# A change to a kernel

A Trainium2 kernel in Tile. Each change is traced through the code before it is run; then its result is given, and at the end why.

## The inputs

From the reference program:

~~~python
D_MODEL = 2048
BATCH = 1
SEQ = 256
DEPTH = 1
CHUNK = 64
Q_BLOCK = 128
N_MEM = 256
EPS = 1e-6
ROPE_THETA = 500000.0
FOX_HEADS = 8
FOX_DIM = 128
FOX_W = FOX_HEADS * FOX_DIM
DIFF_HEADS = 4
DIFF_QK_DIM = 64
DIFF_V_DIM = 2 * DIFF_QK_DIM
DIFF_QK_W = DIFF_HEADS * 2 * DIFF_QK_DIM
DIFF_V_W = DIFF_HEADS * DIFF_V_DIM
ROPE_DIM = DIFF_QK_DIM // 4
MEM_HEADS = 4
MEM_DIM = 128
MEM_W = MEM_HEADS * MEM_DIM
D_FF = 5632
IN_SIZES = (FOX_W, FOX_W, FOX_W, FOX_HEADS, DIFF_QK_W, DIFF_QK_W, DIFF_V_W, MEM_W)
D_IN = sum(IN_SIZES)
kernel_name = 'hybrid_gated_fox_diffattn_macaron_block'
_drawn_inputs = setup_inputs
def setup_inputs(seed: int = 0) -> dict:
    key = jax.random.key(seed)
    ks = iter(jax.random.split(key, 48))
    L = DEPTH
    def nrm(shape, fan_in):
        return jax.random.normal(next(ks), shape, jnp.float32) * fan_in ** -0.5
    def gain(n):
        return 1.0 + 0.05 * jax.random.normal(next(ks), (L, n), jnp.float32)
    return {
        'x': jax.random.normal(next(ks), (BATCH, SEQ, D_MODEL), jnp.float32),
        'mem': jax.random.normal(next(ks), (BATCH, N_MEM, D_MODEL), jnp.float32),
        'ffn1_pre_g': gain(D_MODEL),
        'ffn1_w_gate': nrm((L, D_MODEL, D_FF), D_MODEL),
        'ffn1_w_up': nrm((L, D_MODEL, D_FF), D_MODEL),
        'ffn1_w_down': nrm((L, D_FF, D_MODEL), D_FF),
        'ffn1_post_g': gain(D_MODEL),
        'mix_pre_g': gain(D_MODEL),
        'w_in': nrm((L, D_MODEL, D_IN), D_MODEL),
        'fox_f_bias': jax.random.uniform(next(ks), (L, FOX_HEADS), jnp.float32, 1.0, 4.0),
        'diff_lambda_q1': 0.1 * jax.random.normal(next(ks), (L, DIFF_QK_DIM), jnp.float32),
        'diff_lambda_k1': 0.1 * jax.random.normal(next(ks), (L, DIFF_QK_DIM), jnp.float32),
        'diff_lambda_q2': 0.1 * jax.random.normal(next(ks), (L, DIFF_QK_DIM), jnp.float32),
        'diff_lambda_k2': 0.1 * jax.random.normal(next(ks), (L, DIFF_QK_DIM), jnp.float32),
        'diff_head_g': gain(DIFF_V_DIM),
        'mem_norm_g': gain(D_MODEL),
        'w_mem_kv': nrm((L, D_MODEL, 2 * MEM_W), D_MODEL),
        'w_branch_fox': nrm((L, FOX_W, D_MODEL), FOX_W),
        'w_branch_diff': nrm((L, DIFF_V_W, D_MODEL), DIFF_V_W),
        'w_branch_mem': nrm((L, MEM_W, D_MODEL), MEM_W),
        'w_merge_gate': nrm((L, D_MODEL, 3 * D_MODEL), D_MODEL),
        'b_merge_gate': 0.02 * jax.random.normal(next(ks), (L, 3 * D_MODEL), jnp.float32),
        'w_out': nrm((L, D_MODEL, D_MODEL), D_MODEL),
        'mix_post_g': gain(D_MODEL),
        'ffn2_pre_g': gain(D_MODEL),
        'ffn2_w_gate': nrm((L, D_MODEL, D_FF), D_MODEL),
        'ffn2_w_up': nrm((L, D_MODEL, D_FF), D_MODEL),
        'ffn2_w_down': nrm((L, D_FF, D_MODEL), D_FF),
        'ffn2_post_g': gain(D_MODEL),
    }
def setup_inputs(seed=0):
    import zlib
    import numpy as np
    out = dict(_drawn_inputs(seed))
    spreads = {}
    factors = {'diff_lambda_q1': 200.0,
     'mem_norm_g': 8.0,
     'b_merge_gate': 8.0,
     'ffn2_post_g': 3.466,
     'diff_lambda_q2': 64.0,
     'diff_lambda_k2': 64.0,
     'diff_head_g': 8.0,
     'fox_f_bias': 3.739}
    for name, (base, spread) in spreads.items():
        noise = np.random.default_rng([zlib.crc32(name.encode()), seed]).standard_normal(out[name].shape)
        drawn = base * np.exp(spread * noise) if base else spread * noise
        out[name] = __import__('jax').numpy.asarray(drawn.astype(out[name].dtype))
    for name, factor in factors.items():
        out[name] = (out[name] * factor).astype(out[name].dtype)
    return out
~~~

## The kernel

This version passes the check below. Parts that the changes do not touch are left out, as marked.

~~~python
import math
from contextlib import ExitStack
import concourse.bass as bass
import concourse.tile as tile
from concourse import mybir
from concourse._compat import with_exitstack
F32 = mybir.dt.float32
F32R = mybir.dt.float32r
BF16 = mybir.dt.bfloat16
AF = mybir.ActivationFunctionType
ALU = mybir.AluOpType
AX = mybir.AxisListType
PSUM = bass.MemoryType.PSUM
P = 128
D = 2048
S = 256
KT = D // P
FF = 5632
FT = FF // P
NB = 428
NBS = 448
EPS = 1e-6
LAM_INIT = 0.8 - 0.6 * math.exp(-0.3 * 0)
NEG = -1e30
LINE = 256
OFF = 8
C_G1, C_GM, C_GMEM, C_G2, C_B, C_HG = 0, 16, 32, 48, 64, 112
N_COLS = 113
class Stream:
    def __init__(self, nc, raw_pool, split_pool, n_raw, n_split):
        self.nc = nc
        self.raw_pool, self.split_pool = raw_pool, split_pool
        self.raw_bufs, self.split_bufs = n_raw, n_split
        self.aps, self.plan, self.left = [], [], []
        self.raw, self.split = {}, {}
        self.loaded = self.done = self.pos = self.used = 0
        self.extra_pool = None
    def add(self, name, *aps, extra=()):
        n = len(self.aps)
        self.aps += aps
        self.left += [2] * len(aps)
        for half in range(2):
            for i in range(len(aps)):
                self.plan.append((name, n + i, half, half in extra))
    def new_raw(self):
        t = self.raw_pool.tile([P, D], F32, tag="raw", name="raw")
        self.raw[self.loaded] = t
        self.loaded += 1
        return t, self.aps[self.loaded - 1]
    def load(self):
        first = next((i for i, n in enumerate(self.left) if n), len(self.aps))
        while self.loaded < min(first + self.raw_bufs, len(self.aps)):
            t, ap = self.new_raw()
            self.nc.sync.dma_start(out=t[:, :ap.shape[-1]], in_=ap)
    def ahead(self, most=8):
        for _ in range(most):
            if self.done == len(self.plan):
                break
            _, r, half, extra = self.plan[self.done]
            if extra:
                if self.extra_pool is None:
                    break
                pool, tag = self.extra_pool, "x"
            else:
                if sum(not p[3] for p in self.plan[self.used:self.done]) == self.split_bufs:
                    break
                pool, tag = self.split_pool, ""
            self.load()
            w = self.aps[r].shape[-1] // 4
            off, step = (OFF, NBS) if w == NB else (0, w)
            src = self.raw[r][:, half * 2 * w:(half + 1) * 2 * w].rearrange("p (k n) -> p k n", k=2)
            hi, lo = (pool.tile([P, D // 2], F32R, tag=t + tag, name=t, align_bytes=LINE)[:, off:off + 2 * step]
                      .rearrange("p (k n) -> p k n", k=2)[:, :, 0:w] for t in ("hi", "lo"))
            for i in range(2) if self.done == 0 else (slice(0, 2),):
                self.nc.scalar.copy(out=hi[:, i], in_=src[:, i])
                self.nc.vector.tensor_tensor(out=lo[:, i], in0=src[:, i], in1=hi[:, i].bitcast(F32), op=ALU.subtract)
            self.split[self.done] = (hi, lo)
            self.left[r] -= 1
            if not self.left[r]:
                del self.raw[r]
            self.done += 1
        self.load()
    def take(self, name, n=1):
        j = self.pos
        assert all(p[0] == name for p in self.plan[j:j + n]), (self.plan[j], name)
        self.ahead(j + n - self.done)
        self.pos += n
        return [self.split.pop(i) for i in range(j, j + n)]
    def release(self, n=1):
        self.used += n
        assert self.used <= self.pos
@with_exitstack
def tile_block(ctx, tc, x, mem, f1gu, f1d, wqk, wv, wmkv, wgate, wbr, wout, f2gu, f2d,
               cols, rows, lamv, fbias, cf, cb, rope, out):
    nc = tc.nc
    pers = ctx.enter_context(tc.tile_pool(name="pers", bufs=1, side="right"))
    rawp = ctx.enter_context(tc.tile_pool(name="rawp", bufs=3, side="right"))
    splitp = ctx.enter_context(tc.tile_pool(name="splitp", bufs=4, side="right"))
    small = ctx.enter_context(tc.tile_pool(name="small", bufs=4, side="right"))
    mmp = ctx.enter_context(tc.tile_pool(name="mmp", bufs=4, space=PSUM))
    trp = ctx.enter_context(tc.tile_pool(name="trp", bufs=4, space=PSUM))
    x_sb = pers.tile([P, 2, D], F32, name="x_sb")
    colt = pers.tile([P, N_COLS], F32, name="colt")
    ident = pers.tile([P, P], F32, name="ident")
    mhalf = pers.tile([P, 1], F32, name="mhalf")
# ... lines 106 to 108 left out
    warm = small.tile([P, 1], F32, name="warm", bufs=1)
    nc.scalar.activation(out=warm, in_=mhalf, func=AF.Silu)
    st = Stream(nc, rawp, splitp, 3, 4)
    st.add("gu1", f1gu[0, 0], f1gu[1, 0])
    for m in range(1, FT):
        st.add("gate1", f1gu[0, m])
        st.add("up1", f1gu[1, m])
# ... lines 116 to 129 left out
    for i in range(16):
        st.add("out", wout[i], extra={12: (1,), 13: (0, 1)}.get(i, ()))
    st.add("gu2", f2gu[0, 0], f2gu[1, 0])
    for m in range(1, FT):
        st.add("gate2", f2gu[0, m])
        st.add("up2", f2gu[1, m])
    for i in range(4 * 11):
        st.add("down2", f2d[i])
    class Fillers:
        def __init__(self, gap, most):
            self.gap, self.most, self.now, self.waiting, self.active = gap, most, 0, [], []
        def add(self, steps, delay=0):
            self.waiting.append((self.now + delay, list(steps)))
        def __call__(self, drain=False):
            self.now += 1
# ... lines 145 to 151 left out
            if self.waiting and len(self.active) < self.most and (drain or self.now >= self.waiting[0][0]):
                u = [self.now, self.waiting.pop(0)[1]]
                u[1].pop(0)()
                if u[1]:
                    self.active.append(u)
        def left(self):
            return self.waiting or self.active
    fill = Fillers(3, 2)
    def rows_of(pool, n, off, **kw):
        t = pool.tile([P, n * 2 * S + OFF], F32R, align_bytes=LINE, **kw)
        return t[:, off:off + n * 2 * S].rearrange("p (k s n) -> p k s n", k=n, s=2)
    def mm_a(bank, w, kk, act, k, start, stop):
        hi, lo = w
        i, c = kk // 4, slice(kk % 4 * P, (kk % 4 + 1) * P)
        nc.tensor.matmul(bank, lhsT=hi[:, i, c], rhs=act[:, k].rearrange("p s n -> p (s n)"),
                         start=start, stop=False)
        nc.tensor.matmul(bank[:, 0:S], lhsT=lo[:, i, c], rhs=act[:, k, 0], start=False, stop=stop)
    def new_bank(name):
        return mmp.tile([P, 512], F32, tag="mm", name=name)
    def proj_a(name, act):
        bank = new_bank("mm_a")
        for half in range(2):
            st.ahead()
            w, = st.take(name)
            for kk in range(8):
                k = half * 8 + kk
                mm_a(bank, w, kk, act, k, k == 0, k == KT - 1)
            st.release()
            fill()
        return bank
    def proj_a2(name, act, inserts=()):
        banks = [new_bank("mm_a2") for _ in range(2)]
        inserts = dict(inserts)
        for half in range(2):
            ws = st.take(name, 2)
            for kk in range(8):
                k = half * 8 + kk
                inserts.get(k, lambda: None)()
                for i in range(2):
                    mm_a(banks[i], ws[i], kk, act, k, k == 0, k == KT - 1)
            st.release(2)
        return banks
    def mm_b(bank, piece, w, act, t, k0, start, stop):
        hi, lo = piece
        for kk in range(2):
            xh = act[:, k0 + kk, 0, t * P:(t + 1) * P]
            xl = act[:, k0 + kk, 1, t * P:(t + 1) * P]
            wh, wl = hi[:, kk], lo[:, kk]
            o = bank[:, 0:w]
            nc.tensor.matmul(o, lhsT=xh, rhs=wh, start=start and kk == 0, stop=False)
            nc.tensor.matmul(o, lhsT=xh, rhs=wl, start=False, stop=False)
            nc.tensor.matmul(o, lhsT=xl, rhs=wh, start=False, stop=stop and kk == 1)
    def proj_b(name, act, nk, w, banks=None, start=True, stop=True, lag=0, first_done=None, inserts=()):
        if banks is None:
            banks = [new_bank("mm_b") for _ in range(2)]
        pieces = nk // 2
        for i in range(pieces - lag):
            st.ahead()
            p, = st.take(name)
            for t in range(2):
                mm_b(banks[t], p, w, act, t, 2 * i, start and i == 0, stop and i == pieces - 1)
            st.release()
            fill()
        if lag:
            st.ahead()
            ws = st.take(name, lag)
            inserts = dict(inserts)
            for t in range(2):
                for j in range(lag):
                    i = pieces - lag + j
                    mm_b(banks[t], ws[j], w, act, t, 2 * i, start and i == 0, stop and i == pieces - 1)
                    if t == 1:
                        st.release()
                        inserts.get(j, lambda: None)()
                if t == 0:
                    first_done(banks[0])
        return banks
    def split_to(hi, lo, src, scale=None):
        if scale is None:
            nc.scalar.copy(out=hi, in_=src)
            nc.vector.tensor_tensor(out=lo, in0=src, in1=hi.bitcast(F32), op=ALU.subtract)
        else:
            nc.scalar.activation(out=hi, in_=src, func=AF.Copy, scale=scale)
            nc.vector.scalar_tensor_tensor(out=lo, in0=src, scalar=scale, in1=hi.bitcast(F32),
                                           op0=ALU.mult, op1=ALU.subtract)
    def rsqrt(r, ms):
        nc.gpsimd.tensor_tensor(out=r, in0=ms, in1=mhalf.to_broadcast(list(r.shape)), op=ALU.pow)
    def rstd_of(acc, n, name):
        ms = small.tile([P, 1], F32, tag="ms", name="ms_" + name)
        r = small.tile([P, 1], F32, tag="rstd", name="rstd_" + name, bufs=6)
        nc.vector.reduce_sum(out=ms, in_=acc, axis=AX.X)
        nc.vector.tensor_scalar(out=ms, in0=ms, scalar1=1.0 / n, scalar2=EPS, op0=ALU.mult, op1=ALU.add)
        rsqrt(r, ms)
        return r
    def square_sum(acc, src):
        junk = small.tile([P, 512], BF16, tag="junk", name="junk", bufs=1)
        nc.scalar.activation(out=junk, in_=src, func=AF.Square, accum_out=acc)
    def chunk(src, t, c):
        return src[:, t, 512 * c:512 * (c + 1)]
    def token_rstd(src, t):
        acc = small.tile([P, 4], F32, tag="acc", name="acc")
        for c in range(4):
            square_sum(acc[:, c:c + 1], chunk(src, t, c))
        return rstd_of(acc, D, "tok")
    def transpose_to(dst, src, t, k0, gcol, pool, parts=1):
        tr = trp.tile([P, 4, P], F32, tag="tr", name="tr_h")
        tg = pool.tile([P, 4, P], F32, tag="tg", name="tg", bufs=2)
        for kk in range(4):
            nc.tensor.transpose(tr[:, kk], src[:, kk * P:(kk + 1) * P], ident)
        for kk in range(4):
            nc.scalar.activation(out=tg[:, kk], in_=tr[:, kk], func=AF.Copy, scale=colt[:, gcol + kk:gcol + kk + 1])
        def split():
            n = 4 // parts
            for i in range(0, 4, n):
                hi = dst[:, k0 + i:k0 + i + n, 0, t * P:(t + 1) * P]
                lo = dst[:, k0 + i:k0 + i + n, 1, t * P:(t + 1) * P]
                nc.vector.tensor_copy(out=hi, in_=tg[:, i:i + n])
                nc.vector.tensor_tensor(out=lo, in0=tg[:, i:i + n], in1=hi.bitcast(F32), op=ALU.subtract)
        return split
    def row_of(rs, pool):
        tr = trp.tile([P, 512], F32, tag="tr", name="tr_row")
        for t in range(2):
            nc.tensor.matmul(tr[:, t * P:(t + 1) * P], lhsT=rs[t].to_broadcast([P, P]), rhs=ident,
                             start=True, stop=True)
        row = pool.tile([P, S], F32, name="rrow")
        nc.scalar.copy(out=row, in_=tr[:, 0:S])
        return row
    class PostProj:
        def __init__(self, name, act, nk, row, pool, factor):
            self.name, self.act, self.nk, self.row, self.pool, self.factor = name, act, nk, row, pool, factor
            self.fg = pool.tile([P, 2, D], F32, name="fg")
            self.acc = [small.tile([P, 4], F32, tag="acc", name="accp") for _ in range(2)]
            self.r = [None, None]
            self.base = [None, None]
            self.g = {}
            self.load_g(0)
        def load_g(self, n):
            if n < 4:
                self.g[n] = self.pool.tile([P, 512], F32, tag="g", name="g_row", bufs=1)
                nc.scalar.dma_start(out=self.g[n], in_=rows[self.row:self.row + 1, 512 * n:512 * (n + 1)]
                                    .partition_broadcast(P)[:, 0])
        def gain(self, n, t, bank):
            nc.vector.tensor_tensor(out=chunk(self.fg, t, n), in0=bank, in1=self.g[n], op=ALU.mult)
        def evac(self, n, t, bank):
            self.gain(n, t, bank)
            square_sum(self.acc[t][:, n:n + 1], bank)
        def body(self):
            for n in range(3):
                banks = proj_b(self.name, self.act, self.nk, 512)
                for t in range(2):
                    self.evac(n, t, banks[t])
                self.load_g(n + 1)
            f = self.factor ** -2
            for t in range(2):
                ssq = small.tile([P, 1], F32, tag="ssq", name="ssq_post")
                self.base[t] = small.tile([P, 1], F32, tag="base", name="base")
                nc.vector.reduce_sum(out=ssq, in_=self.acc[t][:, 0:3], axis=AX.X)
                nc.vector.tensor_scalar(out=self.base[t], in0=ssq, scalar1=f / D, scalar2=f * EPS,
                                        op0=ALU.mult, op1=ALU.add)
        def last(self, **kw):
            return proj_b(self.name, self.act, self.nk, 512, **kw)
        def scale(self, t, bank):
            square_sum(self.acc[t][:, 3:4], bank)
            ms = small.tile([P, 1], F32, tag="ms", name="ms_post")
            self.r[t] = small.tile([P, 1], F32, tag="rstd", name="rstd_post", bufs=6)
            nc.vector.scalar_tensor_tensor(out=ms, in0=self.acc[t][:, 3:4], scalar=self.factor ** -2 / D,
                                           in1=self.base[t], op0=ALU.mult, op1=ALU.add)
            rsqrt(self.r[t], ms)
            self.gain(3, t, bank)
        def update(self, t, c):
            xs = chunk(x_sb, t, c)
            nc.vector.scalar_tensor_tensor(out=xs, in0=chunk(self.fg, t, c), scalar=self.r[t], in1=xs,
                                           op0=ALU.mult, op1=ALU.add)
    def lr_sum(dst, bank, tmp_pool, scale=1.0):
        left = tmp_pool.tile([P, S], F32, tag="left", name="left", bufs=2)
        nc.scalar.activation(out=left, in_=bank[:, 0:S], func=AF.Copy, scale=scale)
        if scale == 1.0:
            nc.vector.tensor_tensor(out=dst, in0=bank[:, S:2 * S], in1=left, op=ALU.add)
        else:
            nc.vector.scalar_tensor_tensor(out=dst, in0=bank[:, S:2 * S], scalar=scale, in1=left,
                                           op0=ALU.mult, op1=ALU.add)
    def times_row(dst, row):
        if row is not None:
            nc.vector.tensor_tensor(out=dst, in0=dst, in1=row, op=ALU.mult)
    def ffn_up(idx, hT, stats, setup, inserts=()):
        first = []
        for m in range(FT):
            bu = None
            if m == 0:
                bg, bu = proj_a2(f"gu{idx}", hT, inserts)
                stats()
                first.append(proj_a(f"gate{idx}", hT))
                row, tp, gh = setup()
            else:
                bg = first.pop() if first else proj_a(f"gate{idx}", hT)
            ga = tp.tile([P, S], F32, tag="ga", name="ga", bufs=1)
            lr_sum(ga, bg, tp)
            times_row(ga, row)
            sg = tp.tile([P, S], F32, tag="sg", name="sg", bufs=1)
            nc.scalar.activation(out=sg, in_=ga, func=AF.Silu)
            times_row(sg, row)
            if bu is None:
                bu = proj_a(f"up{idx}", hT)
            up = tp.tile([P, S], F32, tag="ga", name="up", bufs=1)
            lr_sum(up, bu, tp)
            nc.vector.tensor_tensor(out=up, in0=sg, in1=up, op=ALU.mult)
            split_to(gh[:, m, 0], gh[:, m, 1], up)
        return gh
    ya_stack, yb_stack = ExitStack(), ExitStack()
    h1_stack, g1_stack = ExitStack(), ExitStack()
    hpool = h1_stack.enter_context(tc.tile_pool(name="hT1", bufs=1, side="right", reuse_waits="tile"))
    tp1 = h1_stack.enter_context(tc.tile_pool(name="ft1", bufs=1, side="right", reuse_waits="tile"))
    gp1 = g1_stack.enter_context(tc.tile_pool(name="gh1", bufs=1, side="left", reuse_waits="tile"))
    hT1 = rows_of(hpool, KT, OFF, name="hT1")
    gh1 = rows_of(gp1, FT, 0, name="gh1")
    def load_x(c):
        for t in range(2):
            nc.sync.dma_start(out=chunk(x_sb, t, c), in_=x[t * P:(t + 1) * P, 512 * c:512 * (c + 1)])
# ... lines 370 to 378 left out
    def x_in(c):
        for t in range(2):
            transpose_to(hT1, chunk(x_sb, t, c), t, 4 * c, C_G1 + 4 * c, tp1)()
    x_in(0)
    st.ahead(2)
    xr = []
    ffn_up(1, hT1, lambda: xr.extend(token_rstd(x_sb, t) for t in range(2)), lambda: (row_of(xr, hpool), tp1, gh1),
           {1: lambda: x_in(1), 3: lambda: st.ahead(1), 5: lambda: x_in(2), 7: lambda: st.ahead(1),
            8: lambda: x_in(3), 10: lambda: st.ahead(2)})
    h1_stack.close()
    yap = ya_stack.enter_context(tc.tile_pool(name="yap", bufs=1, side="right", reuse_waits="tile"))
    fg_stack = ExitStack()
    fgp = fg_stack.enter_context(tc.tile_pool(name="fg1", bufs=1, side="right", reuse_waits="tile"))
    mha = rows_of(yap, 8, 0, tag="y", name="mha")
    macc = [small.tile([P, 4], F32, name=f"macc{t}", bufs=1) for t in range(2)]
    order = [(c, t) for c in range(4) for t in range(2)]
    mem_c = {}
    def mem_load(i):
        if i < 8:
            c, t = order[i]
            mem_c[i] = fgp.tile([P, 512], F32, tag="mc", name="mem_c", bufs=2)
            nc.scalar.dma_start(out=mem_c[i], in_=mem[t * P:(t + 1) * P, 512 * c:512 * (c + 1)])
    def mem_turn(i, dst):
        c, t = order[i]
        m = mem_c.pop(i)
        transpose_to(dst, m, t, 4 * (c % 2), C_GMEM + 4 * c, fgp)()
        square_sum(macc[t][:, c:c + 1], m)
        mem_load(i + 2)
    post1 = PostProj("down1", gh1, FT, 0, fgp, 0.5)
    mem_load(0)
    mem_load(1)
    for i in range(4):
        fill.add([lambda: None] * 2 + [lambda i=i: mem_turn(i, mha)])
    post1.body()
    banks = post1.last()
    for t in range(2):
        post1.scale(t, banks[t])
# ... lines 416 to 418 left out
    h2p = h2_stack.enter_context(tc.tile_pool(name="h2p", bufs=1, side="left", reuse_waits="tile"))
    ybp = yb_stack.enter_context(tc.tile_pool(name="ybp", bufs=1, side="left", reuse_waits="tile"))
    h2T = rows_of(h2p, KT, OFF, tag="h", name="h2T")
    mhb = rows_of(ybp, 8, 0, tag="y", name="mhb")
    def x1_update(i):
        if i < 8:
            post1.update(order[i][1], order[i][0])
    def x1_step(i):
        c, t = order[i]
        x1_update(i + 1)
        transpose_to(h2T, chunk(x_sb, t, c), t, 4 * c, C_GM + 4 * c, fgp)()
    for i in range(4):
        fill.add([lambda i=i: (x1_update(0) if i == 0 else None, mem_turn(4 + i, mhb))])
        fill.add([lambda i=i: x1_step(i)])
    for i in range(4, 8):
        fill.add([lambda i=i: x1_step(i)])
# ... lines 435 to 441 left out
    zp = mix.enter_context(tc.tile_pool(name="zp", bufs=2, side="right", reuse_waits="tile"))
    at_stack = ExitStack()
    ap = at_stack.enter_context(tc.tile_pool(name="ap", bufs=1, side="left", reuse_waits="tile"))
    wk = at_stack.enter_context(tc.tile_pool(name="wk", bufs=2, side="left", reuse_waits="tile"))
    mem_k = ap.tile([P, 4, S], F32, name="mem_k")
    mem_v = ap.tile([P, 2, 512], F32, name="mem_v")
    mk = [wk.tile([P, 512], F32, tag="dqk", name="mk", bufs=4) for _ in range(2)]
# ... lines 449 to 453 left out
        fill.add([lambda t=t: hr.append(token_rstd(x_sb, t))])
# ... lines 455 to 457 left out
    def memk_transpose(hp):
        tr = trp.tile([P, 2, 2, P], F32, tag="tr", name="tr_mk")
        for hh in range(2):
            for t in range(2):
                o = (2 * hp + hh) * P
                nc.tensor.transpose(tr[:, hh, t], mk[t][:, o:o + P], ident)
        nc.scalar.copy(out=mem_k[:, 2 * hp:2 * hp + 2].rearrange("p h n -> p (h n)"),
                       in_=tr.rearrange("p h t n -> p (h t n)"))
    for hp in range(2):
        fill.add([lambda hp=hp: memk_transpose(hp)])
    vv = ap.tile([P, 2, 1536], F32, name="vv")
    zf = ap.tile([P, 2, 8], F32, name="zf")
    qkd = ap.tile([P, 8, S], F32, name="qkd")
    cbt = ap.tile([P, 3 * P + 16], BF16, name="cbt")
# ... lines 472 to 477 left out
    ropet = ap.tile([P, 2, 2, 8], F32, name="ropet")
    nc.scalar.dma_start(out=ropet, in_=rope)
    lamw = wk.tile([P, 512], F32, tag="pt", name="lamw")
    lamt = lamw[:, 0:256].rearrange("p (a n) -> p a n", a=4)
    nc.scalar.dma_start(out=lamt, in_=lamv.partition_broadcast(P))
    fbt = ap.tile([P, 8], F32, name="fbt")
    nc.scalar.dma_start(out=fbt, in_=fbias.partition_broadcast(P)[:, 0])
    lam = ap.tile([P, 1], F32, name="lam")
    def lambda_of():
        lt = lamw[:, 256:384].rearrange("p (a n) -> p a n", a=2)
        ld = wk.tile([P, 2], F32, tag="ld", name="ld", bufs=1)
        le = wk.tile([P, 2], F32, tag="le", name="le", bufs=1)
        for i in range(2):
            nc.vector.tensor_tensor(out=lt[:, i], in0=lamt[:, 2 * i], in1=lamt[:, 2 * i + 1], op=ALU.mult)
        nc.vector.reduce_sum(out=ld, in_=lt, axis=AX.X)
        nc.scalar.activation(out=le, in_=ld, func=AF.Exp)
        nc.vector.tensor_tensor(out=lam, in0=le[:, 0:1], in1=le[:, 1:2], op=ALU.subtract)
        nc.vector.tensor_scalar(out=lam, in0=lam, scalar1=LAM_INIT, scalar2=None, op0=ALU.add)
    dqk = [wk.tile([P, 512], F32, tag="dqk", name="dqk", bufs=4) for _ in range(4)]
# ... lines 497 to 501 left out
    def rope_apply(i):
        for t in range(2):
# ... lines 504 to 508 left out
            tw = wk.tile([P, 512], F32, tag="pt", name="rp")
# ... lines 510 to 514 left out
    def rope_transpose(i, hp):
        tr = trp.tile([P, 2, 2, P], F32, tag="tr", name="tr_d")
        for hh in range(2):
            for t in range(2):
                o = (2 * hp + hh) * P
                nc.tensor.transpose(tr[:, hh, t], dqk[2 * i + t][:, o:o + P], ident)
        dst = qkd[:, 4 * i + 2 * hp:4 * i + 2 * hp + 2].rearrange("p h n -> p (h n)")
        src = tr.rearrange("p h t n -> p (h t n)")
        if i == 0:
            nc.vector.tensor_scalar(out=dst, in0=src, scalar1=0.125, scalar2=None, op0=ALU.mult)
        else:
            nc.scalar.copy(out=dst, in_=src)
    f3 = ap.tile([96, S], BF16, name="f3")
    def forget_gate():
        d = {}
        def s1():
            utt = wk.tile([P, 512], F32, tag="pt", name="utt")
            nc.scalar.dma_start(out=utt, in_=cf[:, P:P + 2 * S])
            z = wk.tile([P, 2, 8], F32, tag="fz0", name="fz", bufs=1)
            a1 = wk.tile([P, 2, 8], F32, tag="fz1", name="fa", bufs=1)
            u = wk.tile([P, 2, 8], F32, tag="fz2", name="fu", bufs=1)
            w = wk.tile([P, 2, 8], F32, tag="fz3", name="fw", bufs=1)
            lw = wk.tile([P, 2, 8], F32, tag="fz4", name="flw", bufs=1)
# ... lines 538 to 548 left out
            lf = wk.tile([P, 2, 96], F32, tag="lf", name="lf", bufs=1)
# ... lines 550 to 553 left out
        def s2():
            ps = trp.tile([P, 512], F32, tag="tr", name="fps")
            for t in range(2):
                nc.tensor.matmul(ps[0:96, 0:S], lhsT=d["lf"][:, t], rhs=d["ut"][:, t], start=(t == 0), stop=(t == 1))
            ff = wk.tile([P, S], F32, tag="e", name="ff", bufs=6)[0:96]
            nc.vector.tensor_copy(out=ff, in_=ps[0:96, 0:S])
            pb = wk.tile([96, S], BF16, tag="fb", name="fb", bufs=1)
            for r in range(3):
                nc.vector.tensor_copy(out=pb, in_=ff)
                nc.vector.tensor_copy(out=f3[32 * r:32 * r + 32], in_=pb[32 * r:32 * r + 32])
                if r < 2:
                    nc.vector.tensor_tensor(out=ff, in0=ff, in1=pb, op=ALU.subtract)
# ... lines 566 to 568 left out
    def softmax_stats(s_aps, tag="e", bufs=6):
        nm = small.tile([P, 2], F32, tag="nm", name="nm")
        sm = small.tile([P, 2], F32, tag="sm", name="sm")
        r = small.tile([P, 2], F32, tag="sr", name="sr")
# ... lines 573 to 575 left out
        for t in range(2):
            e = wk.tile([P, S], F32, tag=tag, name="e", bufs=bufs)[:, 0:s_aps[t].shape[-1]]
# ... lines 578 to 581 left out
    def softmax(s_aps):
        es, rs = softmax_stats(s_aps)
        for e, r in zip(es, rs):
            nc.vector.tensor_scalar(out=e, in0=e, scalar1=r, scalar2=None, op0=ALU.mult)
        return es
    def causal_pt(ps):
        tr = trp.tile([P, 3, P], F32, tag="tr", name="tr_p")
        nc.tensor.transpose(tr[:, 0], ps[0][:, 0:P], ident)
        nc.tensor.transpose(tr[:, 1], ps[1][:, 0:P], ident)
        nc.tensor.transpose(tr[:, 2], ps[1][:, P:S], ident)
        pt = wk.tile([P, 512], F32, tag="pt", name="pt")
        nc.vector.tensor_copy(out=pt[:, 0:3 * P], in_=tr.rearrange("p a n -> p (a n)"))
        return pt
    def fox_unit(h, q, k):
        d = {}
        def s1():
            s = trp.tile([P, 2, S], F32, tag="tr", name="s_fox")
# ... lines 599 to 611 left out
        def s2():
            d["pt"] = causal_pt(d["e"])
        def s3():
            o = trp.tile([P, 512], F32, tag="tr", name="o_fox")
            pt = d["pt"]
            nc.tensor.matmul(o[:, 0:S], lhsT=vv[:, 0, h * P:(h + 1) * P], rhs=pt[:, 0:S], start=True, stop=False)
            nc.tensor.matmul(o[:, P:S], lhsT=vv[:, 1, h * P:(h + 1) * P], rhs=pt[:, S:3 * P], start=False, stop=True)
            split_to(y_a[:, h, 0], y_a[:, h, 1], o[:, 0:S])
        return [s1, s2, s3]
    def diff_unit(h):
        d = {}
        def s1(m):
            s = trp.tile([P, 2, S], F32, tag="tr", name="s_diff")
# ... lines 625 to 632 left out
            else:
                es, rs = softmax_stats(aps, "e1", 2)
                for p, e, r in zip(d["p"], es, rs):
                    rl = small.tile([P, 1], F32, tag="rl", name="rl")
                    nc.vector.tensor_scalar(out=rl, in0=r, scalar1=lam, scalar2=-1.0, op0=ALU.mult, op1=ALU.mult)
                    nc.vector.scalar_tensor_tensor(out=p, in0=e, scalar=rl, in1=p, op0=ALU.mult, op1=ALU.add)
        def s2():
            d["pt"] = causal_pt(d["p"])
        def s3():
            o = trp.tile([P, 2, P], F32, tag="tr", name="o_diff")
# ... lines 643 to 648 left out
            yd = wk.tile([P, 2, P], F32, tag="yd", name="yd", bufs=2)
            ms = small.tile([P, 2], F32, tag="ms2", name="ms2")
            r = small.tile([P, 2], F32, tag="r2", name="r2")
# ... lines 652 to 659 left out
        def s4():
            tr = trp.tile([P, 2, P], F32, tag="tr", name="tr_yd")
            for t in range(2):
                nc.tensor.transpose(tr[:, t], d["yd"][:, t], ident)
            split_to(y_b[:, h, 0], y_b[:, h, 1], tr.rearrange("p t n -> p (t n)"), scale=colt[:, C_HG:C_HG + 1])
        return [lambda: s1(0), lambda: s1(1), s2, s3, s4]
    def mem_unit(h, q):
        d = {}
        def s1():
            s = trp.tile([P, 2, S], F32, tag="tr", name="s_mem")
            d["e"] = []
            for t in range(2):
                nc.tensor.matmul(s[:, t], lhsT=q[:, t * P:(t + 1) * P], rhs=mem_k[:, h], start=True, stop=True)
            d["e"] = softmax([s[:, t] for t in range(2)])
        def s2():
            tr = trp.tile([P, 2, 2, P], F32, tag="tr", name="tr_pm")
            for kb in range(2):
                for t in range(2):
                    nc.tensor.transpose(tr[:, kb, t], d["e"][t][:, kb * P:(kb + 1) * P], ident)
            pt = wk.tile([P, 512], F32, tag="pt", name="pt_m")
            nc.vector.tensor_copy(out=pt, in_=tr.rearrange("p a t n -> p (a t n)"))
            d["pt"] = pt
        def s3():
            o = trp.tile([P, 512], F32, tag="tr", name="o_mem")
            for kb in range(2):
                nc.tensor.matmul(o[:, 0:S], lhsT=mem_v[:, kb, h * P:(h + 1) * P], rhs=d["pt"][:, kb * S:(kb + 1) * S],
                                 start=(kb == 0), stop=(kb == 1))
            split_to(y_b[:, 4 + h, 0], y_b[:, 4 + h, 1], o[:, 0:S])
        return [s1, s2, s3]
    for n in range(6):
        banks = proj_b("v", h2T, KT, NB)
# ... lines 691 to 712 left out
    def head(name, scale=1.0):
        v = wk.tile([P, S], F32, tag="q", name=name, bufs=6)
        lr_sum(v, proj_a("qk", h2T), zp, scale=scale)
        times_row(v, hrow)
        return v
# ... lines 718 to 724 left out
    for m in range(KT):
        zs = []
        for b in range(3):
            z = zp.tile([P, S], F32, tag="z", name="z", bufs=4)
# ... lines 729 to 731 left out
        if m == 0:
# ... lines 733 to 735 left out
            mgp = mg_stack.enter_context(tc.tile_pool(name="mgp", bufs=1, side="left", reuse_waits="tile"))
# ... lines 737 to 739 left out
        for half in range(2):
# ... lines 741 to 748 left out
        for b in range(3):
# ... lines 750 to 752 left out
            br = zp.tile([P, S], F32, tag="br", name="br")
# ... lines 754 to 759 left out
    mix.close()
    ya_stack.close()
    h3T = rows_of(h2p, KT, OFF, tag="h", name="h3T")
    fg_stack = ExitStack()
    fgp = fg_stack.enter_context(tc.tile_pool(name="fgm", bufs=1, side="right", reuse_waits="tile"))
    st.extra_pool = fg_stack.enter_context(tc.tile_pool(name="xsplit", bufs=3, side="right", reuse_waits="tile"))
    post2 = PostProj("out", mT, KT, 1, fgp, 1.0)
    def x2_in(t, c, parts=1):
        return transpose_to(h3T, chunk(x_sb, t, c), t, 4 * c, C_G2 + 4 * c, fgp, parts)
    h3r = []
    def first_half(bank):
        post2.scale(0, bank)
        for c in range(4):
            post2.update(0, c)
    post2.body()
    banks = post2.last(lag=7, first_done=first_half,
                       inserts={1: lambda: x2_in(0, 0)(), 2: lambda: (x2_in(0, 1)(), x2_in(0, 2)()),
                                3: lambda: x2_in(0, 3)(), 5: lambda: st.ahead(2)})
    post2.scale(1, banks[1])
    post2.update(1, 0)
    post2.update(1, 1)
    splits = [x2_in(1, 0, 2), x2_in(1, 1)]
    def turn(c):
        splits.append(x2_in(1, c))
    splits.pop(0)()
    g2_stack, tp2_stack = ExitStack(), ExitStack()
    def setup2():
        row = row_of(h3r, h2p)
        fg_stack.close()
        mg_stack.close()
        yb_stack.close()
        tp = tp2_stack.enter_context(tc.tile_pool(name="ft2", bufs=1, side="left", reuse_waits="tile"))
        gp = g2_stack.enter_context(tc.tile_pool(name="gh2", bufs=1, side="right", reuse_waits="tile"))
        return row, tp, rows_of(gp, FT, 0, name="gh2")
    gh2 = ffn_up(2, h3T, lambda: h3r.extend(token_rstd(x_sb, t) for t in range(2)), setup2,
                 {1: lambda: (splits.pop(0)(), post2.update(1, 2), st.ahead(1)), 2: lambda: (turn(2), post2.update(1, 3)),
                  4: lambda: (splits.pop(0)(), st.ahead(1)), 5: lambda: turn(3), 8: lambda: splits.pop(0)(),
                  10: lambda: st.ahead(2)})
    tp2_stack.close()
    h2_stack.close()
    with tc.tile_pool(name="fg2", bufs=1, side="left", reuse_waits="tile") as fgp:
        post3 = PostProj("down2", gh2, FT, 2, fgp, 0.5)
        def finish(t, bank):
            post3.scale(t, bank)
            for c in range(4):
                post3.update(t, c)
                nc.sync.dma_start(out=out[t * P:(t + 1) * P, 512 * c:512 * (c + 1)], in_=chunk(x_sb, t, c))
        post3.body()
        banks = post3.last(lag=4, first_done=lambda bank: finish(0, bank))
        finish(1, banks[1])
    g2_stack.close()
def _tiles_a(w):
    k, m = w.shape
    return w.reshape(k // P, P, m // P, P).transpose(2, 1, 0, 3).reshape(m // P, P, k)
def _tiles_b(w, n):
    k, m = w.shape
    return w.reshape(k // 512, 4, P, m // n, n).transpose(3, 0, 2, 1, 4).reshape(m // n * (k // 512), P, 4 * n)
def kernel(**inputs):
    import ml_dtypes
# ... lines 819 to 821 left out
    I = {n: np.asarray(a) for n, a in inputs.items()}
    W = {n: (a[0] if n not in ("x", "mem") else a) for n, a in I.items()}
# ... lines 824 to 852 left out
    arrs = {
        "x": W["x"][0], "mem": W["mem"][0],
        "f1gu": np.stack([_tiles_a(W["ffn1_w_gate"]), _tiles_a(W["ffn1_w_up"])]),
        "f1d": _tiles_b(W["ffn1_w_down"], 512),
        "wqk": _tiles_a(np.concatenate(qk, axis=1)),
        "wv": _tiles_b(np.concatenate([dq, dk, dv, ff, fv], axis=1), NB),
# ... lines 859 to 862 left out
        "f2gu": np.stack([_tiles_a(W["ffn2_w_gate"]), _tiles_a(W["ffn2_w_up"])]),
# ... lines 864 to 869 left out
    for name, a in arrs.items():
        a = np.ascontiguousarray(a)
        arrays["in_" + name] = a
        args.append(nc.dram_tensor("in_" + name, a.shape, mybir.dt.from_np(a.dtype), kind="ExternalInput").ap())
    args.append(nc.dram_tensor("out_0", (S, D), F32, kind="ExternalOutput").ap())
# ... lines 875 to 880 left out
~~~

## The check

Each version is built for the chip and then run in the instruction-level simulator with its race detector on. The run must end, and the outputs must be finite and agree with the reference within bounds. A version can fail by a data race, a semaphore race, a deadlock, NaN or inf, wrong values, a read of memory that it has not written, or a refusal by the build. The simulator fills memory that was never written with NaN and refuses most reads of bytes that still belong to an earlier tile. Tile gives a tile its slot at its first write; tiles of one tag take their slots in the order in which the code first writes them, while other ready work may be reordered; a deadlock over slots is found when the kernel is built.

## Change 1, to the kernel above

~~~diff
--- before.py
+++ after.py
@@ -17,6 +17,7 @@
 KT = D // P
 FF = 5632
 FT = FF // P
+FB = FF // 512
 NB = 428
 NBS = 448
 EPS = 1e-6
@@ -71,7 +72,7 @@
             src = self.raw[r][:, half * 2 * w:(half + 1) * 2 * w].rearrange("p (k n) -> p k n", k=2)
             hi, lo = (pool.tile([P, D // 2], F32R, tag=t + tag, name=t, align_bytes=LINE)[:, off:off + 2 * step]
                       .rearrange("p (k n) -> p k n", k=2)[:, :, 0:w] for t in ("hi", "lo"))
-            for i in range(2) if self.done == 0 else (slice(0, 2),):
+            for i in range(2) if self.done < 2 else (slice(0, 2),):
                 self.nc.scalar.copy(out=hi[:, i], in_=src[:, i])
                 self.nc.vector.tensor_tensor(out=lo[:, i], in0=src[:, i], in1=hi[:, i].bitcast(F32), op=ALU.subtract)
             self.split[self.done] = (hi, lo)
@@ -109,10 +110,14 @@
     warm = small.tile([P, 1], F32, name="warm", bufs=1)
     nc.scalar.activation(out=warm, in_=mhalf, func=AF.Silu)
     st = Stream(nc, rawp, splitp, 3, 4)
-    st.add("gu1", f1gu[0, 0], f1gu[1, 0])
-    for m in range(1, FT):
-        st.add("gate1", f1gu[0, m])
-        st.add("up1", f1gu[1, m])
+    def add_up(idx, w):
+        for i in range(4):
+            st.add(f"gu{idx}", w[0, i], w[1, i])
+        for n in range(1, FB):
+            for j, name in enumerate(("gate", "up")):
+                for i in range(4):
+                    st.add(f"{name}{idx}", w[j, 4 * n + i])
+    add_up(1, f1gu)
     for i in range(4 * 11):
         st.add("down1", f1d[i])
     for g in range(2):
@@ -129,10 +134,7 @@
         st.add("br", wbr[m])
     for i in range(16):
         st.add("out", wout[i], extra={12: (1,), 13: (0, 1)}.get(i, ()))
-    st.add("gu2", f2gu[0, 0], f2gu[1, 0])
-    for m in range(1, FT):
-        st.add("gate2", f2gu[0, m])
-        st.add("up2", f2gu[1, m])
+    add_up(2, f2gu)
     for i in range(4 * 11):
         st.add("down2", f2d[i])
     class Fillers:
@@ -179,18 +181,6 @@
             st.release()
             fill()
         return bank
-    def proj_a2(name, act, inserts=()):
-        banks = [new_bank("mm_a2") for _ in range(2)]
-        inserts = dict(inserts)
-        for half in range(2):
-            ws = st.take(name, 2)
-            for kk in range(8):
-                k = half * 8 + kk
-                inserts.get(k, lambda: None)()
-                for i in range(2):
-                    mm_a(banks[i], ws[i], kk, act, k, k == 0, k == KT - 1)
-            st.release(2)
-        return banks
     def mm_b(bank, piece, w, act, t, k0, start, stop):
         hi, lo = piece
         for kk in range(2):
@@ -201,7 +191,8 @@
             nc.tensor.matmul(o, lhsT=xh, rhs=wh, start=start and kk == 0, stop=False)
             nc.tensor.matmul(o, lhsT=xh, rhs=wl, start=False, stop=False)
             nc.tensor.matmul(o, lhsT=xl, rhs=wh, start=False, stop=stop and kk == 1)
-    def proj_b(name, act, nk, w, banks=None, start=True, stop=True, lag=0, first_done=None, inserts=()):
+    def proj_b(name, act, nk, w, banks=None, start=True, stop=True, lag=0, first_done=None, inserts=(), steps=()):
+        steps = dict(steps)
         if banks is None:
             banks = [new_bank("mm_b") for _ in range(2)]
         pieces = nk // 2
@@ -212,6 +203,7 @@
                 mm_b(banks[t], p, w, act, t, 2 * i, start and i == 0, stop and i == pieces - 1)
             st.release()
             fill()
+            steps.get(i, lambda: None)()
         if lag:
             st.ahead()
             ws = st.take(name, lag)
@@ -225,6 +217,22 @@
                         inserts.get(j, lambda: None)()
                 if t == 0:
                     first_done(banks[0])
+        return banks
+    def proj_b2(name, act, groups, inserts):
+        banks = [[None, None], [None, None]]
+        for group in groups:
+            ws = {}
+            for t in range(2):
+                for i in group:
+                    inserts.get((i, t), lambda: None)()
+                    if t == 0:
+                        ws[i] = st.take(name, 2)
+                    for j in range(2):
+                        if i == 0:
+                            banks[j][t] = new_bank("mm_b2")
+                        mm_b(banks[j][t], ws[i][j], 512, act, t, 2 * i, i == 0, i == KT // 2 - 1)
+                    if t == 1:
+                        st.release(2)
         return banks
     def split_to(hi, lo, src, scale=None):
         if scale is None:
@@ -295,9 +303,9 @@
         def evac(self, n, t, bank):
             self.gain(n, t, bank)
             square_sum(self.acc[t][:, n:n + 1], bank)
-        def body(self):
+        def body(self, steps=()):
             for n in range(3):
-                banks = proj_b(self.name, self.act, self.nk, 512)
+                banks = proj_b(self.name, self.act, self.nk, 512, steps=steps if n == 0 else ())
                 for t in range(2):
                     self.evac(n, t, banks[t])
                 self.load_g(n + 1)
@@ -333,36 +341,53 @@
     def times_row(dst, row):
         if row is not None:
             nc.vector.tensor_tensor(out=dst, in0=dst, in1=row, op=ALU.mult)
-    def ffn_up(idx, hT, stats, setup, inserts=()):
-        first = []
-        for m in range(FT):
-            bu = None
-            if m == 0:
-                bg, bu = proj_a2(f"gu{idx}", hT, inserts)
-                stats()
-                first.append(proj_a(f"gate{idx}", hT))
-                row, tp, gh = setup()
+    def ffn_up(idx, hT, rstd, setup, groups, inserts):
+        state = {}
+        def gated(t, bank):
+            nc.scalar.activation(out=state["s"][:, t], in_=bank, func=AF.Silu, scale=rstd[t])
+        def product(t, bank):
+            sg = state["s"]
+            nc.vector.scalar_tensor_tensor(out=sg[:, t], in0=bank, scalar=rstd[t], in1=sg[:, t],
+                                           op0=ALU.mult, op1=ALU.mult)
+            nc.vector.transpose(out=state["z"][:, t], in_=sg[:, t])
+        def regroup():
+            for a in range(4):
+                src = state["z"][32 * a:32 * a + 32].rearrange("j t (q c) -> j t q c", q=4)
+                for t in range(2):
+                    nc.sync.dma_start(out=state["w"][:, t, a].rearrange("(q j) c -> q j c", q=4),
+                                      in_=src[:, t].rearrange("j q c -> q j c"))
+        def split(n):
+            src = state["w"].rearrange("p t a (k i) -> p k (t a) i", k=4)
+            hi, lo = (state["gh"][:, 4 * n:4 * n + 4, i].rearrange("p k (g i) -> p k g i", i=32) for i in range(2))
+            for k in range(4):
+                split_to(hi[:, k], lo[:, k], src[:, k])
+        def open_block():
+            for name, shape in (("s", [P, 2, 512]), ("z", [P, 2, 512]), ("w", [P, 2, 4, P])):
+                state[name] = state["tp"].tile(shape, F32, tag="f" + name, name="f" + name, bufs=1)
+        late = {}
+        for n in range(FB):
+            if n == 0:
+                bg, bu = proj_b2(f"gu{idx}", hT, groups, inserts)
+                state["tp"], state["gh"] = setup()
+                open_block()
+                for t in range(2):
+                    gated(t, bg[t])
             else:
-                bg = first.pop() if first else proj_a(f"gate{idx}", hT)
-            ga = tp.tile([P, S], F32, tag="ga", name="ga", bufs=1)
-            lr_sum(ga, bg, tp)
-            times_row(ga, row)
-            sg = tp.tile([P, S], F32, tag="sg", name="sg", bufs=1)
-            nc.scalar.activation(out=sg, in_=ga, func=AF.Silu)
-            times_row(sg, row)
-            if bu is None:
-                bu = proj_a(f"up{idx}", hT)
-            up = tp.tile([P, S], F32, tag="ga", name="up", bufs=1)
-            lr_sum(up, bu, tp)
-            nc.vector.tensor_tensor(out=up, in0=sg, in1=up, op=ALU.mult)
-            split_to(gh[:, m, 0], gh[:, m, 1], up)
-        return gh
+                bg = proj_b(f"gate{idx}", hT, KT, 512, steps=late)
+                open_block()
+                for t in range(2):
+                    gated(t, bg[t])
+                bu = proj_b(f"up{idx}", hT, KT, 512)
+            for t in range(2):
+                product(t, bu[t])
+            late = {1: regroup, 6: lambda n=n: split(n)}
+        return state["gh"], late
     ya_stack, yb_stack = ExitStack(), ExitStack()
     h1_stack, g1_stack = ExitStack(), ExitStack()
     hpool = h1_stack.enter_context(tc.tile_pool(name="hT1", bufs=1, side="right", reuse_waits="tile"))
-    tp1 = h1_stack.enter_context(tc.tile_pool(name="ft1", bufs=1, side="right", reuse_waits="tile"))
     gp1 = g1_stack.enter_context(tc.tile_pool(name="gh1", bufs=1, side="left", reuse_waits="tile"))
-    hT1 = rows_of(hpool, KT, OFF, name="hT1")
+    tp1 = g1_stack.enter_context(tc.tile_pool(name="ft1", bufs=1, side="left", reuse_waits="tile"))
+    hT1 = rows_of(hpool, KT, 0, name="hT1")
     gh1 = rows_of(gp1, FT, 0, name="gh1")
     def load_x(c):
         for t in range(2):
@@ -378,13 +403,17 @@
     load_x(3)
     def x_in(c):
         for t in range(2):
-            transpose_to(hT1, chunk(x_sb, t, c), t, 4 * c, C_G1 + 4 * c, tp1)()
+            transpose_to(hT1, chunk(x_sb, t, c), t, 4 * c, C_G1 + 4 * c, hpool)()
     x_in(0)
     st.ahead(2)
-    xr = []
-    ffn_up(1, hT1, lambda: xr.extend(token_rstd(x_sb, t) for t in range(2)), lambda: (row_of(xr, hpool), tp1, gh1),
-           {1: lambda: x_in(1), 3: lambda: st.ahead(1), 5: lambda: x_in(2), 7: lambda: st.ahead(1),
-            8: lambda: x_in(3), 10: lambda: st.ahead(2)})
+    x_r = []
+    def setup1():
+        x_r.extend(token_rstd(x_sb, t) for t in range(2))
+        return tp1, gh1
+    _, late1 = ffn_up(1, hT1, x_r, setup1, [[i] for i in range(8)],
+                      {(0, 1): lambda: (st.ahead(2), x_in(1)), (1, 1): lambda: st.ahead(2), (2, 0): lambda: x_in(2),
+                       (2, 1): lambda: st.ahead(2), (3, 1): lambda: st.ahead(2), (4, 0): lambda: x_in(3),
+                       (4, 1): lambda: st.ahead(2), (5, 1): lambda: st.ahead(2), (6, 1): lambda: st.ahead(2)})
     h1_stack.close()
     yap = ya_stack.enter_context(tc.tile_pool(name="yap", bufs=1, side="right", reuse_waits="tile"))
     fg_stack = ExitStack()
@@ -409,7 +438,7 @@
     mem_load(1)
     for i in range(4):
         fill.add([lambda: None] * 2 + [lambda i=i: mem_turn(i, mha)])
-    post1.body()
+    post1.body(late1)
     banks = post1.last()
     for t in range(2):
         post1.scale(t, banks[t])
@@ -759,7 +788,7 @@
         split_to(mT[:, m, 0], mT[:, m, 1], acc)
     mix.close()
     ya_stack.close()
-    h3T = rows_of(h2p, KT, OFF, tag="h", name="h3T")
+    h3T = rows_of(h2p, KT, 0, tag="h", name="h3T")
     fg_stack = ExitStack()
     fgp = fg_stack.enter_context(tc.tile_pool(name="fgm", bufs=1, side="right", reuse_waits="tile"))
     st.extra_pool = fg_stack.enter_context(tc.tile_pool(name="xsplit", bufs=3, side="right", reuse_waits="tile"))
@@ -778,24 +807,20 @@
     post2.scale(1, banks[1])
     post2.update(1, 0)
     post2.update(1, 1)
-    splits = [x2_in(1, 0, 2), x2_in(1, 1)]
-    def turn(c):
-        splits.append(x2_in(1, c))
-    splits.pop(0)()
-    g2_stack, tp2_stack = ExitStack(), ExitStack()
+    g2_stack = ExitStack()
     def setup2():
-        row = row_of(h3r, h2p)
+        h3r.extend(token_rstd(x_sb, t) for t in range(2))
         fg_stack.close()
         mg_stack.close()
         yb_stack.close()
-        tp = tp2_stack.enter_context(tc.tile_pool(name="ft2", bufs=1, side="left", reuse_waits="tile"))
         gp = g2_stack.enter_context(tc.tile_pool(name="gh2", bufs=1, side="right", reuse_waits="tile"))
-        return row, tp, rows_of(gp, FT, 0, name="gh2")
-    gh2 = ffn_up(2, h3T, lambda: h3r.extend(token_rstd(x_sb, t) for t in range(2)), setup2,
-                 {1: lambda: (splits.pop(0)(), post2.update(1, 2), st.ahead(1)), 2: lambda: (turn(2), post2.update(1, 3)),
-                  4: lambda: (splits.pop(0)(), st.ahead(1)), 5: lambda: turn(3), 8: lambda: splits.pop(0)(),
-                  10: lambda: st.ahead(2)})
-    tp2_stack.close()
+        tp = g2_stack.enter_context(tc.tile_pool(name="ft2", bufs=1, side="right", reuse_waits="tile"))
+        return tp, rows_of(gp, FT, 0, name="gh2")
+    gh2, late2 = ffn_up(2, h3T, h3r, setup2, [[0, 1]] + [[i] for i in range(2, 8)],
+                        {(1, 0): lambda: x2_in(1, 0)(), (0, 1): lambda: (post2.update(1, 2), x2_in(1, 1)()),
+                         (1, 1): lambda: (post2.update(1, 3), st.ahead(2), x2_in(1, 2)()),
+                         (2, 1): lambda: (st.ahead(2), x2_in(1, 3)()), (3, 1): lambda: st.ahead(2),
+                         (4, 1): lambda: st.ahead(2), (5, 1): lambda: st.ahead(2), (6, 1): lambda: st.ahead(2)})
     h2_stack.close()
     with tc.tile_pool(name="fg2", bufs=1, side="left", reuse_waits="tile") as fgp:
         post3 = PostProj("down2", gh2, FT, 2, fgp, 0.5)
@@ -804,7 +829,7 @@
             for c in range(4):
                 post3.update(t, c)
                 nc.sync.dma_start(out=out[t * P:(t + 1) * P, 512 * c:512 * (c + 1)], in_=chunk(x_sb, t, c))
-        post3.body()
+        post3.body(late2)
         banks = post3.last(lag=4, first_done=lambda bank: finish(0, bank))
         finish(1, banks[1])
     g2_stack.close()
@@ -814,6 +839,9 @@
 def _tiles_b(w, n):
     k, m = w.shape
     return w.reshape(k // 512, 4, P, m // n, n).transpose(3, 0, 2, 1, 4).reshape(m // n * (k // 512), P, 4 * n)
+def _tiles_up(w):
+    k, m = w.shape
+    return _tiles_b(w.reshape(k, m // 512, 4, 4, 32).transpose(0, 1, 3, 2, 4).reshape(k, m), 512)
 def kernel(**inputs):
     import ml_dtypes
     import numpy as np
@@ -852,7 +880,7 @@
     rope = np.stack([np.cos(ang), np.sin(ang)], axis=1).astype(np.float32).reshape(2, P, 2, 8).transpose(1, 0, 2, 3)
     arrs = {
         "x": W["x"][0], "mem": W["mem"][0],
-        "f1gu": np.stack([_tiles_a(W["ffn1_w_gate"]), _tiles_a(W["ffn1_w_up"])]),
+        "f1gu": np.stack([_tiles_up(W["ffn1_w_gate"]), _tiles_up(W["ffn1_w_up"])]),
         "f1d": _tiles_b(W["ffn1_w_down"], 512),
         "wqk": _tiles_a(np.concatenate(qk, axis=1)),
         "wv": _tiles_b(np.concatenate([dq, dk, dv, ff, fv], axis=1), NB),
@@ -860,7 +888,7 @@
         "wgate": _tiles_a(W["w_merge_gate"]),
         "wbr": _tiles_a(np.concatenate([W["w_branch_fox"], W["w_branch_diff"], W["w_branch_mem"]], axis=0)),
         "wout": _tiles_b(W["w_out"], 512),
-        "f2gu": np.stack([_tiles_a(W["ffn2_w_gate"]), _tiles_a(W["ffn2_w_up"])]),
+        "f2gu": np.stack([_tiles_up(W["ffn2_w_gate"]), _tiles_up(W["ffn2_w_up"])]),
         "f2d": _tiles_b(W["ffn2_w_down"], 512),
         "cols": cols, "rows": rows, "lamv": lamv, "fbias": W["fox_f_bias"].reshape(1, 8),
         "cf": cf, "cb": cb, "rope": rope,
~~~

### Trace

1. Hunks in order.
- `FB = FF // 512` is 11.
- `self.done < 2` splits the first two pieces by halves.
- `add_up` replaces the gate/up plan, 44 tiles per matrix. `proj_a2` goes.
- `proj_b` gains `steps`. `proj_b2` uses four `mm` banks. `body` passes `steps` on when n is 0.
- `ffn_up` becomes token-major, with tiles `fs`, `fz`, `fw`, `nc.vector.transpose`, the DMAs of `regroup`, and `split`.
- `tp1` moves from `h1_stack` (right) to `g1_stack` (left). `tg` of `x_in` moves into `hpool`. hT1 and h3T start at offset 0.
- The FFN2 setup and inserts change; `ft2` moves right.
- `_tiles_up` permutes the host columns.

2. Does the stream order match the takes? `st.add("gu1", w[0,i], w[1,i])` plans gate half 0, up half 0, gate half 1, up half 1. `take(name, 2)` for pair i therefore gives (gate, up) of k rows 2i and 2i+1. Pair 0 is halves 0 of tile 0, pair 3 halves 1 of tile 1, pair 7 halves 1 of tile 3. Later blocks take 8 gate pieces and then 8 up pieces, four tiles each. The order agrees.

3. Do the split slots suffice? In FFN1, `ahead(2)` at (0,1) has used=0, done=2 and reaches 4; then `release(2)`. At (1,1) used=2, done=4 reaches 6, and the reused slots' readers (pair 0) are already traced. At (6,1) used=12, done=14 reaches 16. In FFN2 the group `[0, 1]` takes 4 pieces before its first release, exactly `split_bufs`; (1,1) runs after the release for pair 0. No slot cycle appears.

4. Is the activation written before its read? FFN1: `x_in(0)` covers k 0–3, (0,1) k 4–7 for pair 2, (2,0) k 8–11 for pair 4, and (4,0) k 12–15 for pair 6. FFN2, t=1: (1,0) writes chunk 0 before pair 0 with t=1; (0,1) chunk 1 before pair 2; (1,1) chunk 2, after `post2.update(1, 2)`; (2,1) chunk 3, after `post2.update(1, 3)`. For t=0 all four chunks come from the inserts of `post2.last`. Closed.

5. PSUM: four `mm` banks and four `tr` banks make eight. Each of the four groups has its own full bank, with start at pair 0, kk 0. `gated` and `product` read all four before the next gate bank is written. The PSUM page's warning about two groups sharing a bank does not apply.

6. Is the feature permutation right? The DVE transpose works in 32×32 blocks, as the Trainium skill's Vector engine page says. So `z[32a+j, t, 32b+c]` is token 32a+c, column 32b+j. With b=4q+r, `regroup` intends `w[32q+j, t, a, 32r+i]` to hold column 128q+32r+j. `_tiles_up` puts feature 128K+32Q+J at column 128Q+32K+J, so Q=q, K=r gives feature 128r+p with p=32q+j. `split` writes that to `gh[:, 4n+r]`, token (4t+a)·32+i. The arithmetic is right if the DMA moves what its shapes say.

7. Does the DMA say it legally? The source is `src[:, t].rearrange("j q c -> q j c")`: dim 0 is q, a step of 128 elements along the free dimension, and dim 1 is j, a step of one partition. The destination, `"(q j) c -> q j c"`, also steps partitions in dim 1. The Trainium skill's DMA page says that an SBUF-side pattern whose non-leading dim steps whole partitions builds and runs but mis-addresses on the chip, since only dim 0 selects partitions. Whether this builder refuses it or its simulator walks it flat is not shown. This stays an open fault: at best it depends on flat addressing.

8. Late steps: `late` runs `regroup` at piece 1 and `split` at piece 6 of the next gate, before `open_block` replaces the state. After block 10 they run in `body` at n=0; k rows 40–43 are first read at pieces 20 and 21. The single-buffered `fs`, `fz`, `fw` are rewritten only after those reads are traced. Closed.

9. Space, in bytes per partition. Persistent right side:
- `pers`: 16384+480+512+32 = 17408.
- `rawp`: 3·8192 = 24576.
- `splitp`: 8·4096 = 32768.
- `small`: the visible tags make about 2592.
- Sum: 77344.

The limit on the SBUF page is 224 KiB less 16 KiB of scratch, 212992.

10. FFN1 before: hT1 32800, rrow 1024, ft1 (tg 4096, left 2048, ga 1024, sg 1024) 8192, gh1 (44·512+8)·4 = 90144. With 77344 that is 209504, which fits. After: hpool 32800+4096 = 36896, gh1 90144, ft1 three times 4096 = 12288. The total is 216672, over by 3680.

11. The down1 phase before: `mha` 16416; `fg1` = fg 16384, g 2048, mc 4096, tg 4096 = 26624; gh1 90144; with 77344, 210528. After, `tp1` sits in `g1_stack` beside gh1. It cannot be gone, since `post1.body(late1)` still reads `fz` and `fw`. The total becomes 222816, over by 9824.

12. Does the passing code show a larger limit? Its mixing phase: left h2p 32800, ybp 16416, ap 30240, wk about 30336; right 77344, yap 16416, zp 8192. This makes 211744, with perhaps 1024 more for the row. By these sums the passing FFN1, down1 and mixing phases stay just below 212992, so the sums do not show a larger limit. `kernel` is partly left out, so a smaller scratch setting cannot be excluded.

13. FFN2 after: 77344+90144+12288+32800 = 212576, 416 below the limit, before any row still held in `h2p`. Down2 replaces h2p with `fg2` (18432): 198208, which fits.

14. Weighing. The space overrun does not depend on the schedule, is found when the kernel is built, and is largest in down1. The partition-stepping DMA patterns come second: a refusal if the builder checks them, wrong values if dim 0 alone selects partitions. The stream, banks, late steps and permutation hold. The likeliest first outcome is a build refusal for lack of SBUF. What remains for a pass is an unseen larger SBUF limit together with flat DMA addressing.

Verdict before the run: the build refuses it (chance of passing: 27 in 100).

### Result

The version was refused by the build.

~~~text
ValueError: I-574: neuron-cc cannot compile the DMA traced at kernel.py:357. Its source access pattern on fz_516 is [[128, 4], [1024, 32], [1, 128]] ([step, count] in elements, after Bass reshaped it to match the other side), starting at element 0. Dim 0 has a step of 128, but dim 0 on SB visits partitions, which are 1024 elements apart in this tensor. To stay inside one partition, make that partition dim 0 with a count of 1 and put the steps in later dims, for example tile[p : p + 1, :].rearrange("o (a b) -> o a b", b=...). To visit several partitions, step a multiple of 1024 elements, or issue one DMA for each step of dim 0.
  line 906, in kernel: r = run_bass_kernel_spmd(nc, [arrays], core_ids=[0])
~~~

## Trying a fix

Step 7 found this fault. In the message, dim 0 of the source on `fz_516`, `[128, 4]`, is its `q`; `[1024, 32]` is `j`, the partition step, and `[1, 128]` is `c`. The destination rearrange on `fw` has the same slip. Both sides need partitions in dim 0.

~~~diff
--- before.py
+++ after.py
@@ -353,8 +353,7 @@
         def regroup():
             for a in range(4):
-                src = state["z"][32 * a:32 * a + 32].rearrange("j t (q c) -> j t q c", q=4)
-                for t in range(2):
-                    nc.sync.dma_start(out=state["w"][:, t, a].rearrange("(q j) c -> q j c", q=4),
-                                      in_=src[:, t].rearrange("j q c -> q j c"))
+                for q in range(4):
+                    nc.sync.dma_start(out=state["w"][32 * q:32 * q + 32, :, a],
+                                      in_=state["z"][32 * a:32 * a + 32, :, P * q:P * (q + 1)])
         def split(n):
             src = state["w"].rearrange("p t a (k i) -> p k (t a) i", k=4)
~~~

Each DMA now has the pattern [[1024, 32], [512, 2], [1, 128]] on both sides, with partitions in dim 0. The 16 DMAs of a block, twice the old 8, write all of `fw` with the values of step 6. The refusal came from `run_bass_kernel_spmd`, so the space total that steps 10 and 11 feared has probably been accepted already. What remains is a race or a wrong value that the refusal hid, which looks less likely. Chance of passing: 84 in 100.

The patched version passed the check.

The run confirms that the 16 DMAs per block build and give right values in the simulator; the patched version was not run on a chip. The patch cures the fault and gives up no part of the change. One reading is loose to the point of error: the destination does not have "the same slip". Its dim 0 steps 32 whole partitions; its fault is that `j`, in dim 1, steps partitions too. The loop mends both.

## Why change 1 failed

The rule is that dim 0 of a DMA's SBUF access pattern visits partitions, so with a count above 1 its step must be whole rows of the tensor. The message states it, and the Trainium skill's DMA page adds that a later dim stepping whole partitions mis-addresses, which is what the destination view did. Before the change, `ffn_up` wrote `gh[:, m, 0]` and `gh[:, m, 1]` through `split_to`, with the features already on partitions, so it needed no DMA between SBUF tiles. The patch moves the same elements, so it does not merely quiet the check.

On a chip. The build refuses this version, so no program exists and nothing reaches a chip.

The trace in hindsight. The refusal was forecast on a wrong first cause, SBUF space; the real cause stood second, in step 7, left open between refusal and mis-addressing.

Steps 10 and 11, "over by 3680" and "over by 9824", are false as overruns: the sums 216672 and 222816 recount correctly from the assumed tiles, but the patched version keeps every one of those tiles and pools and builds. Step 14, "The space overrun does not depend on the schedule", is false likewise: no overrun exists. Which assumption failed is not printed; the limit came from the SBUF page and was never shown to be this build's, and step 12 itself left a smaller scratch setting open, since parts of `kernel` are left out.

The result settles step 7's doubt for the source: the builder checks dim 0. The patched version no longer has these patterns.

To carry over. When a change adds a DMA with a side in SBUF, write out that side's [step, count] list and check that dim 0 steps whole partition rows, or has a count of 1, and that no later dim steps partitions. A space total against an assumed limit should not outrank such a pattern.
